# Conformer-style layer with Strassen feed-forwards, chunked delta-rule recurrence, attention and convolution

A Trainium2 kernel in Tile, and a series of changes to it. Each change is traced through the code, then its result is given.

The kernel keeps activations as 128-partition tiles of `N` columns and runs, between two feed-forwards, attention, convolution and recurrent branches in the order given by `PLAN`. For the recurrence, `prep` builds per-chunk tiles (`gr`, `kbt`, `vu`, `ra`, `gc`), and `chunks` walks eight chunks for two tile indices at once while `sample_chunk` closures run beside it. In each chunk TensorE forms values, solved values, state updates and outputs in PSUM banks, ScalarE copies results out to SBUF, and VectorE writes the next state into one of three rotating `self.st` tiles. Each state is block-diagonal, two 64-by-64 head blocks in a 128-by-128 square whose other half is filled with zeros once in `lora`. Waits derived from each tile's reads and writes order the engines, accesses to one bank of a tile are issued in program order, and a few matmuls are marked with `keep_in_program_order`.

## The inputs

The reference program's inputs, by name, type and shape:

~~~text
x_prompt: float32 [1, 512, 1024]
mem_prompt: float32 [1, 256, 1024]
x_sample: float32 [8, 8, 1024]
state_wkv: float32 [1, 8, 8, 64, 64]
state_shift: float32 [1, 8, 1824]
state_conv: float32 [1, 8, 30, 256]
cache_mem_k: float32 [1, 8, 256, 4, 64]
cache_mem_v: float32 [1, 8, 256, 4, 64]
ffn1_norm: float32 [1, 1024]
ffn1_w_up: float32 [1, 1024, 5632]
ffn1_w_down: float32 [1, 2816, 1024]
mix_norm: float32 [1, 1024]
w_in: float32 [1, 1024, 5664]
mu_shift: float32 [1, 1824]
w0: float32 [1, 512]
w_decay_up: float32 [1, 64, 512]
a0: float32 [1, 512]
w_a_up: float32 [1, 64, 512]
w_g_up: float32 [1, 160, 512]
k_k: float32 [1, 512]
k_a: float32 [1, 512]
r_k: float32 [1, 8, 64]
gn_g: float32 [1, 512]
gn_b: float32 [1, 512]
w_rwkv_out: float32 [1, 512, 1024]
glu_b: float32 [1, 512]
conv_w: float32 [1, 31, 256]
conv_b: float32 [1, 256]
conv_ln_g: float32 [1, 256]
conv_ln_b: float32 [1, 256]
w_conv_out: float32 [1, 256, 1024]
w_mem_kv: float32 [1, 1024, 512]
w_xattn_out: float32 [1, 256, 1024]
w_o: float32 [1, 1024, 1024]
ffn2_norm: float32 [1, 1024]
ffn2_w_up: float32 [1, 1024, 5632]
ffn2_w_down: float32 [1, 2816, 1024]
final_norm: float32 [1024]
~~~

## The kernel

This version passes the check below. Parts that the changes do not touch are left out, as marked.

~~~python
from contextlib import ExitStack
import concourse.bass as bass
import concourse.tile as tile
from concourse import mybir
F32 = mybir.dt.float32
F32R = mybir.dt.float32r
AF = mybir.ActivationFunctionType
ALU = mybir.AluOpType
AX = mybir.AxisListType
PSUM = bass.MemoryType.PSUM
DRAM = bass.MemoryType.DRAM
D = 1024
SEQ = 512
NB = 8
TS = 8
N = SEQ + NB * TS
H = N // 2
FF = 2816
NF = FF // 128
FGROUPS = (6, 4, 4, 4, 4)
PLAIN = 5
NORMED = 1
ROOMS = (8, 9, 10, 11, 12, 0, 1, 2, 3, 4, 8, 9, 10, 11, 5, 6, 7, 0, 8, 9, 10, 11)
PLAN = ("A0 P0 I0 Y3 G0 P1 J0 I1 Y3 X1 J1 B0 X3 P2 I2 Y2 X2 P3 J2 X2 I3 C0 Z2 J3 B2 Z4 L0 Z2")
PADN = 8 * 65 + 8 * 9
GRP = 11
NPROB = 36
_COLS = {}
_NCOL = 0
# ... lines 30 to 34 left out
_CC = {"ident": 0, "ones": 128, "bd": 256, "cen": 384, "mp": 512, "ms": 640, "bm": 768, "eye": 776}
_NCC = 776 + GRP * 32
def _q8(t, q):
    return t.rearrange("p (b q) -> p b q", q=q)
class _Builder:
    def __init__(self, tc, a, dbg=None):
        self.tc, self.a, self.nc = tc, a, tc.nc
        self.V, self.A, self.T, self.G = tc.nc.vector, tc.nc.scalar, tc.nc.tensor, tc.nc.gpsimd
        self.dma = tc.nc.sync.dma_start
        self.store = tc.nc.sync.dma_start
        self.made, self.ya = {}, {}
        self.dbg = dbg or (lambda name, t: None)
    def par(self, name, i=0, rows=128):
        c = _COLS[name] + i
        return self.pv[:rows, c:c + 1]
    def con(self, name, w=128):
        return self.cst[:, _CC[name]:_CC[name] + w]
    def weight_pools(self, E=None, raw=0, split=0):
        self.wps, self.wqs, self.nw, self.nq = [self.wp] * 2, [self.wq] * 3, 0, 0
        if E:
            self.wps += [E(self.tc.tile_pool(name="we", bufs=raw, side="right"))] * raw
            self.wqs += [E(self.tc.tile_pool(name="wf", bufs=split, side="right"))] * split
    def wtile(self):
        self.nw += 1
        return self.wps[self.nw % len(self.wps)].tile([128, 1024], F32, name="w")
    def wparts(self):
        self.nq += 1
        return [self.wqs[self.nq % len(self.wqs)].tile([128, 512], F32R, name="w" + t) for t in "hl"]
# ... lines 63 to 72 left out
    def split(self, hi, lo, x):
        self.A.copy(hi, x)
        self.V.tensor_tensor(lo, x, hi.bitcast(F32), ALU.subtract)
    def bank(self, tag="p"):
        return self.ps[tag].tile([128, 512], F32, name=tag, tag=tag)
    def mm3(self, p, w, x, n, h, m=128):
        c = slice(h * H, (h + 1) * H)
        for k in range(n):
            self.mm3k(p, w(0, k * m, (k + 1) * m), w(1, k * m, (k + 1) * m), x[k], c, k, n)
    def mm3k(self, p, wh, wl, x, c, k, n):
        for i, (l, r) in enumerate(((wh, 0), (wh, 1), (wl, 0))):
            self.T.matmul(p, l, x[r][:, c], start=k == 0 and i == 0, stop=k == n - 1 and i == 2)
    def proj(self, src, x, n=8, m=128):
        w = self.wload(src, n * m, 512 // m * m)
        ps = []
        for h in range(2):
            p = self.bank()[:m, :H]
            self.mm3(p, w, x, n, h, m)
            ps.append((slice(h * H, (h + 1) * H), p))
        return ps
    def full(self, tag, *ops):
        for h in range(2):
            c = slice(h * H, (h + 1) * H)
            p = self.bank(tag)[:, :H]
            for i, (l, r) in enumerate(ops):
                self.T.matmul(p, l, r[:, c], start=i == 0, stop=i == len(ops) - 1)
            yield c, p
    def sums(self, tag, ops, sel, c):
        w = sel.shape[1]
        b = self.blocks(c)
        p = self.bank(tag)[:, :len(b) * w]
        for i, (o, _) in enumerate(b):
            for q, t in enumerate(ops):
                self.T.matmul(p[:, i * w:(i + 1) * w], t[:, o:o + 128], sel, start=q == 0, stop=q == len(ops) - 1)
        return p
    def spread(self, tag, r, c=slice(0, N)):
        b = self.blocks(c)
        for i0 in range(0, len(b), 4):
            d = slice(b[i0][0] + b[i0][1], b[i0:i0 + 4][-1][0] + 128)
            p = self.bank(tag)[:, :d.stop - d.start]
            for i, (o, f) in enumerate(b[i0:i0 + 4], i0):
                self.T.matmul(p[:, o + f - d.start:o + 128 - d.start], r[f:, i], self.con("ident")[f:, f:],
                              start=True, stop=True)
            yield d, p
    def heads(self, t, r):
        t = t.rearrange("p (b c) -> p b c", c=64)
        self.A.copy(t, r.unsqueeze(2).broadcast_to([128, 10, 64]))
        return t.rearrange("p (b h) c -> p b (h c)", h=2)
    @staticmethod
    def blocks(c):
        n = (c.stop - c.start) // 128
        b = [(c.start + 128 * i, 0) for i in range(n)]
        if (c.stop - c.start) % 128:
            b.append((c.stop - 128, c.start + 128 * (n + 1) - c.stop))
        return b
    def busy(self, l, r, n):
        p = self.bank()[:, :r.shape[1]]
        for _ in range(n):
            self.tc.keep_in_program_order(self.T.matmul(p, l, r, start=True, stop=True))
    def build(self):
        tc, a = self.tc, self.a
        with ExitStack() as st:
            E = st.enter_context
            cp = E(tc.tile_pool(name="cp", bufs=1))
            self.wp = E(tc.tile_pool(name="wp", bufs=2))
            self.wq = E(tc.tile_pool(name="wq", bufs=3))
            self.xp = E(tc.tile_pool(name="xp", bufs=1))
            dr = E(tc.tile_pool(name="dr", bufs=1, space=DRAM))
            self.dr2 = E(tc.tile_pool(name="dr2", bufs=2, space=DRAM))
            self.pv = cp.tile([128, _NCOL], F32, name="pv")
            self.cst = cp.tile([128, _NCC], F32, name="cst")
            self.eps = cp.tile([128, 2], F32, name="eps")
            self.omu = cp.tile([128, 15], F32, name="omu")
            self.oka = cp.tile([128, 4], F32, name="oka")
            self.d_x1 = [dr.tile([128, N], F32, name=f"d_x1{i}") for i in range(8)]
            self.d_mb = [dr.tile([128, N], F32, name=f"d_mb{i}") for i in range(8)]
            self.d_g0 = [dr.tile([128, N], F32, name=f"d_g0{i}") for i in range(8)]
            self.d_ya = [dr.tile([128, N], F32, name=f"d_ya{i}") for i in range(4)]
            self.d_w = [dr.tile([128, N], F32, name=f"d_w{i}") for i in range(4)]
            self.d_a = [dr.tile([128, N], F32, name=f"d_a{i}") for i in range(4)]
            self.d_gt = [dr.tile([128, N], F32, name=f"d_gt{i}") for i in range(4)]
            s_mem = ExitStack()
            mp = s_mem.enter_context(tc.tile_pool(name="mem", bufs=1))
            with ExitStack() as sf:
                F = sf.enter_context
                self.psum(F, p=8)
                x1p = F(tc.tile_pool(name="x1", bufs=1))
                fp = F(tc.tile_pool(name="f1", bufs=2))
                hp = F(tc.tile_pool(name="h1", bufs=1))
                self.strassen_pools(F)
                self.weight_pools(F, 2, 1)
                x = [x1p.tile([128, N], F32, name=f"x{k}") for k in range(8)]
                idle = fp.tile([128, H], F32, name="m1")[:, :128]
# ... lines 166 to 193 left out
            R = lambda name, bufs=1, st=sr: st.enter_context(tc.tile_pool(name=name, bufs=bufs, side="right"))
# ... lines 195 to 202 left out
            self.b1 = sb.enter_context(tc.tile_pool(name="b1", bufs=1))
            B = lambda name, bufs=1: sl.enter_context(tc.tile_pool(name=name, bufs=bufs))
# ... lines 205 to 209 left out
            for step in PLAN.split():
# ... lines 211 to 230 left out
                else:
                    self.conv(cv, us)
                    s_cv.close()
                    bp = sr.enter_context(tc.tile_pool(name="bp", bufs=1, side="right"))
# ... lines 235 to 241 left out
            x2p = E(tc.tile_pool(name="x2", bufs=1, side="right"))
            x = [x2p.tile([128, N], F32, name=f"x2{k}") for k in range(8)]
            fp = E(tc.tile_pool(name="f2", bufs=2, side="right"))
            with tc.tile_pool(name="mg", bufs=1) as mg, tc.tile_pool(name="mt", bufs=4) as mt:
                self.merge(x, mg, mt)
            sb.close()
            with tc.tile_pool(name="h2", bufs=1) as hp, ExitStack() as sf:
# ... lines 249 to 251 left out
    def padded(t):
        return _q8(t[:, :520], 65), _q8(t[:, 520:592], 9)
    def psum(self, E, **bufs):
        self.ps = {t: E(self.tc.tile_pool(name="ps" + t, bufs=n, space=PSUM)) for t, n in bufs.items()}
    def strassen_pools(self, F):
        self.xe = F(self.tc.tile_pool(name="xe", bufs=1))
        self.sp = F(self.tc.tile_pool(name="sp", bufs=4))
    def xg(self):
        return [[self.xp.tile([128, N], F32R, name=f"x{2 * k + i}") for i in range(2)] for k in range(8)]
    def rstd(self, fp, ss, c):
        q = self.sums("p", [ss], self.con("ones", 1), c)
        t = fp.tile([128, 5], F32, name="rt", bufs=2)[:, :q.shape[1]]
        self.V.tensor_scalar(t, q, 1.0 / D, 1e-6, ALU.mult, ALU.add)
        self.A.activation(t, t, AF.Sqrt)
        self.V.reciprocal(t, t)
        return t
    def rows(self, t, c, r=None):
        for d, p in self.spread("p", t.unsqueeze(2).broadcast_to([128, t.shape[1], 128]), c):
            if r is None:
                return p
            self.A.copy(r[:, d.start - c.start:d.stop - c.start], p)
        return r
    def sumsq(self, fp, ss, x, k, s):
        if k == 0:
            self.A.activation(ss[:, s], x[:, s], AF.Square)
        else:
            sq = fp.tile([128, N], F32, name="t1")
            self.A.activation(sq[:, s], x[:, s], AF.Square)
            self.V.tensor_tensor(ss[:, s], ss[:, s], sq[:, s], ALU.add)
    def operands(self, x, g, r, p):
        V = self.V
        t = self.sp.tile([128, 4, H], F32, name="n", bufs=NORMED)
# ... lines 284 to 286 left out
        two = lambda: self.sp.tile([128, N], F32, name="p").rearrange("p (i c) -> p i c", c=H)
        t13, t24 = two(), two()
        ops = {}
        def part(names, src):
            o = self.xe.tile([128, len(names), 2, H], F32R, name=names[0] + str(p))
            self.split(o[:, :, 0], o[:, :, 1], src)
            ops.update((n, o[:, i]) for i, n in enumerate(names))
# ... lines 294 to 301 left out
    def raws(self, wu, f):
        w = [self.wtile() for _ in range(2)]
        for m in range(2):
            self.dma(w[m], wu[2 * f + m])
        return w
    def strassen(self, fp, w, xs):
        V, A = self.V, self.A
        a11, a12, a21, a22 = (t.rearrange("p (k e c) -> p k e c", e=2, c=128)[:, :, e, :] for t in w for e in range(2))
        def total(u, v):
            s = self.sp.tile([128, N], F32, name="p")[:, :512].rearrange("p (k c) -> p k c", c=128)
            V.tensor_tensor(s, u, v, ALU.add)
            return s
        def product(p, src, b, first):
            hl = self.wparts()
            v = [t.rearrange("p (k c) -> p k c", c=128) for t in hl]
            self.split(v[0], v[1], src)
            for k in range(4):
                c = slice(128 * k, 128 * k + 128)
                for q, (l, o) in enumerate(((0, 0), (0, 1), (1, 0))):
                    self.T.matmul(p, hl[l][:, c], xs[k][b][:, o], start=first and k == 0 and q == 0,
                                  stop=k == 3 and q == 2, skip_group_check=True)
        pa, pb, pc = (self.bank()[:, :H] for _ in range(3))
        m1 = fp.tile([128, H], F32, name="m1")
        t1, t2 = (fp.tile([128, N], F32, name=n) for n in ("t1", "t2"))
# ... lines 326 to 343 left out
    def ffn(self, x, hp, fp, g, wu, wd, done, raw=None, mid=None, kv=()):
        V, A = self.V, self.A
        room = lambda s: [(self.xp if s < 8 else hp).tile([128, N], F32R, name=f"x{2 * s + i}") for i in range(2)]
        xg = self.xg()
        rn = fp.tile([128, N], F32, name="rn", bufs=1)
        c = slice(0, N)
        r = [rn[:, h * H:(h + 1) * H] for h in range(2)]
        for k in range(8):
# ... lines 352 to 355 left out
            if raw:
                if k == 0:
                    pre = [[(slice(h * H, (h + 1) * H), self.bank()[:, :H]) for h in range(2)] for _ in range(3)]
                hl = self.xe.tile([128, 2, 2, H], F32R, name=("t1", "b11")[k // 4] + str(k % 4))
# ... lines 360 to 379 left out
        def plain(f):
            t1, t2 = (fp.tile([128, N], F32, name=n) for n in ("t1", "t2"))
            for i, t in enumerate((t1, t2)):
                for (c, q), ri in zip(up(2 * f + i), r):
                    V.tensor_tensor(t[:, c], q, ri, ALU.mult)
                if i == 0:
                    A.activation(t1, t1, AF.Silu)
            return hidden(f, t1, t2)
        def down(m, h, f0):
            for c, p in self.proj(wd[m, :, f0 * 128:(f0 + len(h)) * 128], h, len(h)):
                V.scalar_tensor_tensor(x[m][:, c], p, 0.5, x[m][:, c], ALU.mult, ALU.add)
        def hidden(f, t1, t2):
            hj = room(ROOMS[f])
            V.tensor_tensor(t2, t2, t1, ALU.mult)
            self.split(hj[0], hj[1], t2)
            return hj
# ... lines 396 to 419 left out
        for m in range(8):
            o = self.xe.tile([128, 2, 2, H], F32R, name=("t1", "b11")[m // 4] + str(m % 4))
# ... lines 422 to 425 left out
        ss = self.sp.tile([128, N], F32, name="p")
# ... lines 427 to 453 left out
    def mem_load(self, mp):
        self.m = [self.xe.tile([128, 2, H], F32R, name=f"b22{k}")[:, :, :256] for k in range(4)]
        self.m += [self.xe.tile([128, 2, 2, H], F32R, name=f"t2{k}")[:, 0, :, :256] for k in range(4)]
# ... lines 457 to 462 left out
        self.kv0 = mp.tile([128, 4, 256], F32, name="kv0")
# ... lines 464 to 487 left out
    def mem_keep(self, kv):
        self.kT = kv.tile([128, 2, 2, 256], F32, name="kT")
        self.vm = kv.tile([128, 2, 256], F32, name="vm")
        self.G.memset(self.kT, 0.0)
        for h in range(2):
            o = slice(64 * h, 64 * h + 64)
            self.A.copy(self.kT[o, :, h, :], self.kv0[o, :2, :])
        self.A.copy(self.vm, self.kv0[:, 2:, :])
    def mix_norm(self, x, fp, s, r):
        if s.start == 0:
            self.xn = self.xg()
        for k in range(8):
            self.dma(self.d_x1[k][:, s], x[k][:, s])
            t = fp.tile([128, N], F32, name="t2")[:, :H]
            self.V.scalar_tensor_tensor(t, x[k][:, s], self.par("gm", k), r, ALU.mult, ALU.mult)
            self.split(self.xn[k][0][:, s], self.xn[k][1][:, s], t)
    def shifted(self, m, out, zp):
        V, A = self.V, self.A
        rows = 96 if m == 14 else 128
        p = self.proj(self.a["w14"] if m == 14 else self.a["win"][m], self.xn, 8, rows)
        self.z.reverse()
        z = self.z[0][:rows]
# ... lines 510 to 515 left out
        t = zp.tile([128, SEQ + 9 * NB], F32, name="zt")[:rows]
        A.activation(t, z[:, :SEQ + 9 * NB], AF.Copy, scale=self.par("mu", m, rows))
        om = self.omu[:rows, m:m + 1]
        V.scalar_tensor_tensor(out[:, :SEQ], z[:, 1:1 + SEQ], om, t[:, :SEQ], ALU.mult, ALU.add)
        V.scalar_tensor_tensor(_q8(out[:, SEQ:], 8), zs[:, :, 1:9], om, _q8(t[:, SEQ:], 9)[:, :, 1:9], ALU.mult, ALU.add)
    def lora(self, lp):
        a = self.a
        self.ssh = lp.tile([128, 15, NB], F32, name="ssh")
        self.sho = lp.tile([128, 15, 9], F32, name="sho")
        self.G.memset(self.sho[:, 14, :], 0.0)
        self.dma(self.ssh, a["ssh"])
        aux = lp.tile([128, 600], F32, name="aux")
        self.t11 = aux[64:96, :N].rearrange("p (h c t) -> p h c t", h=2, c=9)
        self.zz = aux[96:128, :16 * 33].rearrange("p (h c t) -> p h c t", h=2, c=8)
        self.z = [lp.tile([128, SEQ + 81], F32, name=f"z{i}") for i in range(2)]
        self.gi = lp.tile([128, PADN], F32, name="gi")
        self.st = [lp.tile([128, 2, 128], F32, name=f"st{i}") for i in range(3)]
        self.ms = lp.tile([128, NB, 128], F32, name="ms")
        self.ax = lp.tile([128, 9, 64], F32, name="ax")
# ... lines 535 to 539 left out
        for t in self.st + [self.ms, self.ax]:
            self.G.memset(t, 0.0)
        with self.tc.tile_pool(name="lz", bufs=1) as zp:
            self.low_rank(zp)
    def low_rank(self, zp):
        V, A, T, a, b1 = self.V, self.A, self.T, self.a, self.b1
        two = lambda name, n: zp.tile([128, 2, n], F32R, name=name)
        sub = lambda o, x, hi: V.tensor_tensor(o, x, hi.bitcast(F32), ALU.subtract)
        wh, wl, gh, gl = two("wh", 512), zp.tile([128, 512], F32R, name="wl"), two("gh", 512), zp.tile(
            [128, 512], F32R, name="gl")
        xs, lg, gs = two("xs", N), two("lg", N), zp.tile([128, N], F32R, name="gs")
        x = b1.tile([128, N], F32, name="k")
        self.shifted(12, x, b1)
        A.activation(x[:64], x[:64], AF.Tanh)
        for i in range(2):
            o, q = slice(64 * i, 64 * i + 64), slice(64 - 64 * i, 128 - 64 * i)
            A.copy(xs[o, i], x[o])
            sub(xs[q, i], x[o], xs[o, i])
        x = b1.tile([128, N], F32, name="r")
        self.shifted(13, x, b1)
        A.activation(x, x, AF.Sigmoid)
        self.split(lg[:, 0], lg[:, 1], x)
        x = b1.tile([128, N], F32, name="av")[:96]
        self.shifted(14, x, b1)
        A.activation(x, x, AF.Sigmoid)
        A.copy(gs[:96], x)
        sub(gs[32:64], x[32:64], gs[32:64])
        t = b1.tile([128, 1024], F32, name="lt")
        self.dma(t, a["wda"])
        t = t.rearrange("p (i c) -> p i c", i=2)
        A.copy(wh, t)
        for i in range(2):
            o = slice(64 * i, 64 * i + 64)
            sub(wl[o], t[o, i], wh[o, i])
        t = [b1.tile([128, PADN], F32, name=n)[:, :512] for n in ("w", "g")]
        for i in range(2):
            self.dma(t[i], a["wg"][:, 512 * i:512 * i + 512])
            A.copy(gh[:, i], t[i])
        sub(gl, t[0], gh[:, 0])
        sub(gh[64:96, 1], t[1][64:96], gh[64:96, 1])
        def products(*ops):
            for h in range(2):
                c = slice(h * H, (h + 1) * H)
                p = self.bank("g")[:, :H]
                for q, (l, r) in enumerate(ops):
                    T.matmul(p, l, r[:, c], start=q == 0, stop=q == len(ops) - 1)
                yield c, p
        for j in range(4):
            ch = slice(128 * j, 128 * j + 128)
            for i, (par, out, name) in enumerate((("w0", self.d_w, "bv"), ("a0", self.d_a, ("k", "r")[j % 2]))):
                t = b1.tile([128, N], F32, name=name, bufs=2 - i)
                o = slice(64 * i, 64 * i + 64)
                for c, p in products((wh[:, i, ch], xs[:, i]), (wl[o, ch], xs[o, i])):
                    A.activation(t[:, c], p, AF.Sigmoid, bias=self.par(par, j))
                self.store(out[j], t)
            t = b1.tile([128, N], F32, name=("av", "zt")[j % 2])
            for c, p in products((gh[:, 0, ch], lg[:, 0]), (gh[:, 0, ch], lg[:, 1]), (gl[:, ch], lg[:, 0]),
                                 (gh[:96, 1, ch], gs[:96])):
                A.copy(t[:, c], p)
            self.store(self.d_gt[j], t)
    def glu(self, ap, cc):
        V, A, a = self.V, self.A, self.a
        us = []
        self.cs = [cc.tile([128, N], F32, name=f"cc{j}") for j in range(2)]
        for j in range(2):
            up = ap.tile([128, 30 + SEQ], F32, name=f"up{j}")
            ue = ap.tile([128, NB, 38], F32, name=f"ue{j}")
# ... lines 607 to 609 left out
            sg = ap.tile([128, N], F32, name="sg", bufs=2)
# ... lines 611 to 622 left out
    def conv(self, ap, us):
# ... lines 624 to 635 left out
        mean = ap.tile([128, N], F32, name="sg", bufs=2)
# ... lines 637 to 639 left out
        for j in range(2):
            V.tensor_tensor(cs[j], cs[j], mean, ALU.subtract)
            sq.append(ap.tile([128, N], F32, name="sg", bufs=2))
            A.activation(sq[j], cs[j], AF.Square)
        p = self.sums("g", sq, self.con("ones", 1), slice(0, N))
        r = ap.tile([128, 5], F32, name="rt")
# ... lines 646 to 653 left out
    def conv_out(self, bp):
        self.cb = [[bp.tile([128, N], F32R, name=f"cb{j}{i}") for i in "hl"] for j in range(2)]
        for (hi, lo), c in zip(self.cb, self.cs):
            self.split(hi, lo, c)
    def softmax(self, ap, p, s):
        V, A = self.V, self.A
        n = p.shape[1]
        mx = ap.tile([128, 2], F32, name="mx", bufs=2)[:, :n]
        sm = ap.tile([128, 2], F32, name="sm", bufs=2)[:, :n]
# ... lines 663 to 668 left out
    def attention(self, ap, op):
# ... lines 670 to 672 left out
        for j in range(2):
            q.append(ap.tile([128, N], F32, name=f"q{j}"))
            for c, p in self.proj(a["win"][18 + j], self.xn):
                A.copy(q[j][:, c], p)
        self.oc = [[op.tile([128, N], F32R, name=f"oc{j}{i}") for i in "hl"] for j in range(2)]
        for j in range(2):
            for t in range(4):
                ps = self.bank("c").rearrange("p (h m) -> p h m", h=2)
                T.matmul(ps, q[j][:, t * 128:(t + 1) * 128], self.kT[:, j], start=True, stop=True)
                s = ap.tile([128, 2, 256], F32, name="s", bufs=2)
# ... lines 683 to 688 left out
                pt = ap.tile([128, 2, 2, 128], F32, name="pt", bufs=2)
                A.copy(pt, ps.rearrange("p (h m t) -> p h m t", h=2, m=2))
                ps = self.bank("c")[:, :256]
                ot = ap.tile([128, 128], F32, name="ot", bufs=2)
# ... lines 693 to 703 left out
        qs = ap.tile([128, 2, NB, 32], F32, name="qs")
# ... lines 705 to 711 left out
        for g in range(2):
            ps = self.bank("c")[:, :256]
            for b in range(4):
                kc = ap.tile([128, 2, 256], F32, name="kc", bufs=3)
# ... lines 716 to 718 left out
            s = ap.tile([128, 2, 256], F32, name="s", bufs=2)
# ... lines 720 to 724 left out
            pts = ap.tile([128, 256], F32, name="pts")
            A.copy(pts, ps[:, :256])
            for b in range(4):
                vc = ap.tile([128, 2, 256], F32, name="vc", bufs=3)
# ... lines 729 to 742 left out
    def gate(self, pool, n, i):
        g = pool.tile([128, N], F32, name="gate", bufs=2)
        for c, p in self.proj(self.a["win"][20 + 8 * n + i], self.xn):
            self.A.activation(g[:, c], p, AF.Sigmoid)
        return g
    def gated(self, pool, n, wname, y, i, first):
        g = self.gate(pool, n, i)
        for c, p in self.proj(self.a["w" + wname][i], y, 2):
            self.V.tensor_tensor(g[:, c], p, g[:, c], ALU.mult)
        if not first:
            m = pool.tile([128, N], F32, name="gm", bufs=1)
            self.dma(m, self.d_mb[i])
            self.V.tensor_tensor(g, g, m, ALU.add)
        self.store(self.d_mb[i], g)
    def prep(self, j):
# ... lines 758 to 761 left out
        tmp = lambda name, bufs=1: b1.tile([128, N], F32, name=name, bufs=bufs)
        def parts(t, o=0):
            return _q8(t[:, :SEQ], 64), _q8(t[:, SEQ:N], 8)
        k, r, v = tmp("k"), tmp("r"), tmp("v")
        sg = b1.tile([128, 640], F32, name="u1", bufs=2)[:, :N]
        self.dma(sg, self.d_w[j])
        w = b1.tile([128, PADN], F32, name="w")
        g = b1.tile([128, PADN], F32, name="g")
# ... lines 770 to 775 left out
        gc = b2.tile([128, 16], F32, name="gc")
# ... lines 777 to 780 left out
        ra = b2.tile([128, 9, 2, 64], F32, name="ra")
        kb = b1.tile([128, 9, 2, 64], F32, name="kb")
        ra_r = ra[:, 0:8, 0, :], _q8(ra[:, 8, 0, :], 8)
        ra_a = ra[:, 0:8, 1, :], _q8(ra[:, 8, 1, :], 8)
        kb_k = kb[:, 0:8, 0, :], _q8(kb[:, 8, 0, :], 8)
        kb_b = kb[:, 0:8, 1, :], _q8(kb[:, 8, 1, :], 8)
        before = self.padded(g)[0][:, :, 0:64], self.padded(g)[1][:, :, 0:8]
        after = self.padded(g)[0][:, :, 1:65], self.padded(g)[1][:, :, 1:9]
        rafter = self.padded(rg)[0][:, :, 1:65], self.padded(rg)[1][:, :, 1:9]
        self.shifted(4 + j, k, b1)
        sq = b1.tile([128, 640], F32, name="u1", bufs=2)[:, :N]
        A.activation(sq, k, AF.Square, scale=par("kk", j))
        p = self.sums("g", [sq], bd[:, ::64], slice(0, N))
        rt = b1.tile([128, 10], F32, name="rt")
        A.activation(rt, p, AF.Sqrt)
        V.tensor_scalar(rt, rt, 1e-12, None, ALU.max)
        V.reciprocal(rt, rt)
        nr = b1.tile([128, 640], F32, name="u1", bufs=2)[:, :N]
        for c, p in self.spread("g", self.heads(b1.tile([128, 640], F32, name="u1", bufs=2), rt)):
            V.scalar_tensor_tensor(nr[:, c], k[:, c], par("kk", j), p, ALU.mult, ALU.mult)
        for o, x, y in zip(ra_a, parts(nr), before):
            V.scalar_tensor_tensor(o, x, -1.0, y, ALU.mult, ALU.mult)
        V.tensor_tensor(nr, nr, av, ALU.mult)
        for o, x, y in zip(kb_b, parts(nr), rafter):
            V.tensor_tensor(o, x, y, ALU.mult)
        A.activation(av, av, AF.Identity, scale=par("ka", j), bias=self.oka[:, j:j + 1])
        V.tensor_tensor(k, k, av, ALU.mult)
        for o, x, y in zip(kb_k, parts(k), rafter):
            V.tensor_tensor(o, x, y, ALU.mult)
        self.shifted(j, r, b1)
        for o, x, y in zip(ra_r, parts(r), after):
            V.tensor_tensor(o, x, y, ALU.mult)
        V.scalar_tensor_tensor(k, r, par("rk", j), k, ALU.mult, ALU.mult)
        self.shifted(8 + j, v, b1)
        bv = tmp("bv", 2)
        for c, p in self.full("g", (bd, k)):
            V.tensor_tensor(bv[:, c], p, v[:, c], ALU.mult)
        self.dbg(f"v{j}", v)
        self.dbg(f"bv{j}", bv)
        gr = b2.tile([128, 2, 9, 128], F32, name="gr")
        for c in range(0, 9, 4):
            n = min(4, 9 - c)
            m = con("mp" if c < 8 else "ms").unsqueeze(1).broadcast_to([128, n, 128])
            for h in range(2):
                o = slice(64 * h, 64 * h + 64)
                ps = self.bank("g")
                for i in range(n):
                    T.matmul(ps[:, i * 128:(i + 1) * 128], kb[o, c + i].rearrange("p a t -> p (a t)"),
                             ra[o, c + i].rearrange("p a t -> p (a t)"), start=True, stop=True)
                V.tensor_tensor(gr[:, h, c:c + n, :], ps[:, :n * 128].rearrange("p (i t) -> p i t", t=128), m, ALU.mult)
        kbt = b2.tile([128, 9, 128], F32, name="kbt")
        if j % 2 == 0:
            self.vu = self.b3.tile([128, 9, 2, 128], F32, name="vu")
        vu = self.vu[:, :, j % 2, :]
        for c in range(0, 9, 4):
            n = min(4, 9 - c)
            ps = self.bank("g")
            for i in range(n):
                T.transpose(ps[:, i * 128:(i + 1) * 128], kb[:, c + i].rearrange("p a t -> p (a t)"), ident)
            A.copy(kbt[:, c:c + n, :], ps[:, :n * 128].rearrange("p (i t) -> p i t", t=128))
            ps = self.bank("g")
            for i in range(n):
                T.transpose(ps[:64, i * 128:(i + 1) * 128], v[:, (c + i) * 64:(c + i + 1) * 64], ident)
            A.copy(vu[:64, c:c + n, :], ps[:64, :n * 128].rearrange("p (i t) -> p i t", t=128))
        self.made[j] = gr, kbt, vu, ra, gc, bv
    def chains(self, j):
        samples = [s for i in (j, j + 1) for s in self.sample_chunk(i)]
        self.chunks(j, lambda: samples and samples.pop(0)())
        for i in (j, j + 1):
            self.mixed(i)
    def mixed(self, j):
        V, A, T = self.V, self.A, self.T
        con, par, b3 = self.con, self.par, self.b3
        gr, kbt, vu, ra, gc, bv = self.made[j]
        tag = "cg"[j % 2]
        sq, rs = (b3.tile([128, 640], F32, name="u2", bufs=3)[:, :N] for _ in range(2))
        for c0, c1 in ((0, 5), (5, 9)):
            c = slice(64 * c0, 64 * c1)
            p = self.bank(tag)[:, :64 * (c1 - c0)]
            T.matmul(_q8(p, 64), con("cen"), ra[:, c0:c1, 0, :], start=True, stop=True)
            A.copy(rs[:, c], p)
            A.activation(sq[:, c], rs[:, c], AF.Square)
        p = self.sums(tag, [sq], con("bd")[:, ::64], slice(0, N))
        rt = b3.tile([128, 10], F32, name="rt")
        A.activation(rt, p, AF.Sqrt, scale=1.0 / 64, bias=self.eps[:, 0:1])
        V.reciprocal(rt, rt)
        for c, p in self.spread(tag, self.heads(b3.tile([128, 640], F32, name="u2", bufs=3), rt)):
            V.tensor_tensor(rs[:, c], rs[:, c], p, ALU.mult)
        A.activation(rs, rs, AF.Identity, scale=par("gng", j), bias=par("gnb", j))
        V.tensor_tensor(rs, rs, bv, ALU.add)
        gt = b3.tile([128, N], F32, name="gt")
        self.dma(gt, self.d_gt[j])
        V.tensor_tensor(rs, gt, rs, ALU.mult)
        self.dbg(f"ya{j}", rs)
        if j < 2:
            self.store(self.d_ya[j], rs)
        else:
            self.ya[j] = self.room_ya(j)
            self.split(*self.ya[j], rs)
    def room_ya(self, j):
        return [self.b1.tile([128, 640], F32R, name=n, bufs=2)[:, :N] if n == "u1" else self.b1.tile([128, N], F32R, name=n)
                for n in (("k", "r"), ("av", "zt"), ("w", "g"), ("u1", "u1"))[j]]
    def load_ya(self):
        for j in range(2):
            t = self.wtile()[:, :N]
            self.dma(t, self.d_ya[j])
            self.ya[j] = self.room_ya(j)
            self.split(*self.ya[j], t)
    def inverse(self, j):
        V, A = self.V, self.A
        b1, gr = self.b1, self.made[j][0]
        s1 = self.dr2.tile([NPROB, 1024], F32, name="s1")
        s2 = self.dr2.tile([NPROB, 33 * 32], F32, name="s2")
        s3 = self.dr2.tile([18, 32, 33], F32, name="s3")
        np_ = 3 * NPROB
        lt = b1.tile([128, 1024], F32, name="lt")[:np_]
        tt = b1.tile([128, GRP, 32], F32, name="tt")[:np_]
        t2 = b1.tile([128, 368], F32, name="pr")[:np_, :32 * GRP].rearrange("p (t j) -> p t j", j=GRP)
        g18 = gr.rearrange("p h c t -> p (h c) t")
        for b in range(2):
            o = slice(64 + 32 * b, 96 + 32 * b)
# ... lines 902 to 905 left out
        sub = b1.tile([128, 11], F32, name="sub")[:np_]
# ... lines 907 to 910 left out
        for t in [*range(1, 22, 2), *range(23, 32)]:
            m = 2 if t < 22 else 1
            n, e = (t + m - 1) // 3 + 1, t + m
            pr = b1.tile([128, 368], F32, name="pr")[:np_, :n * m * e].rearrange("p (n m e) -> p n m e", n=n, m=m)
            V.tensor_tensor(pr, tt[:, :n, :e].unsqueeze(2).broadcast_to([np_, n, m, e]),
                            l3[:, t:e, :e].unsqueeze(1).broadcast_to([np_, n, m, e]), ALU.mult)
            V.tensor_reduce(tt[:, :n, t:e], pr, op=ALU.add, axis=AX.X)
            if m == 2:
                V.scalar_tensor_tensor(tt[:, :n, t + 1], tt[:, :n, t], sub[:, t // 2:t // 2 + 1], tt[:, :n, t + 1],
                                       ALU.mult, ALU.add)
        A.copy(t2, tt.rearrange("p j t -> p t j"))
        for g in range(3):
# ... lines 923 to 928 left out
    def joined(self, j):
        A, T, gr = self.A, self.T, self.made[j][0]
        t1, zz = self.t11, self.zz
        ps = self.bank("c").rearrange("p (h c t) -> p h c t", h=2, t=32)
        for h in range(2):
            for c in range(8):
                T.matmul(ps[96:128, h, c, :], gr[64:96, h, c, 96:128], t1[:, h, c, :], start=True, stop=True)
        for g in range(3):
            n = min(GRP, 32 - GRP * g)
            A.copy(zz.rearrange("p h c (j g) -> p h c g j", g=3)[:, :, :, g, :n],
                   ps[96:128, :, :, GRP * g:GRP * g + n])
        ps = self.bank("c").rearrange("p (h c t) -> p h c t", h=2, t=32)
        for h in range(2):
            for c in range(8):
                T.matmul(ps[64:96, h, c, :], zz[:, h, c, :32], gr[96:128, h, c, 96:128], start=True, stop=True)
        A.copy(gr[64:96, :, :8, 96:128], ps[64:96])
    def sides(self, j, c, ps, inter):
        T = self.T
        gr, kbt, vu, ra, gc, bv = self.made[j]
        for h in range(2):
            T.matmul(ps[64:, 64 * h:64 * h + 64], gr[:64, h, c, 64:], vu[:64, c, 64 * h:64 * h + 64],
                     start=h == 0 or not inter, stop=not inter)
        for i, (l, r) in enumerate(inter):
            T.matmul(ps[64:, :128], l, r, start=False, stop=i == len(inter) - 1)
        xs = self.b3.tile([128, 128], F32, name="xt")
        self.A.copy(xs[64:], ps[64:, :128])
        return xs
    def solve(self, j, c, ps, xs):
        gr, kbt, vu, ra, gc, bv = self.made[j]
        for h in range(2):
            self.T.matmul(ps[64:, 128 + 64 * h:192 + 64 * h], gr[64:, h, c, 64:], xs[64:, 64 * h:64 * h + 64],
                          start=True, stop=True)
        self.A.copy(vu[64:, c, :], ps[64:, 128:256])
    def outputs(self, j, c, ps, states):
        gr, kbt, vu, ra, gc, bv = self.made[j]
        for h in range(2):
            s = slice(64 * h, 64 * h + 64)
            self.T.matmul(ps[s, 384:448], vu[:, c, s], gr[:, h, c, :64], start=True, stop=not states)
        for i, (t, m) in enumerate(states):
            self.T.matmul(ps[:, 384 + t.start:384 + t.stop], m, ra[:, c, 0, t], start=False, stop=i == len(states) - 1)
        self.A.copy(ra[:, c, 0, :], ps[:, 384:448])
    def chunks(self, j, beside):
        V, A, T = self.V, self.A, self.T
        made = [self.made[j + i] for i in range(2)]
        vb = self.vu
        parts = [(i, h, slice(64 * h, 64 * h + 64)) for i in range(2) for h in range(2)]
        col = lambda o, i, h: slice(o + 128 * i + 64 * h, o + 128 * i + 64 * h + 64)
        def values(c):
            ps = self.bank("c")
            for i, h, s in parts:
                gr, kbt, vu, ra, gc, bv = made[i]
                p = T.matmul(ps[64:, col(0, i, h)], gr[:64, h, c, 64:], vu[:64, c, s], start=i == h == 0, stop=not c,
                             skip_group_check=True)
                if c:
                    self.tc.keep_in_program_order(p)
            return ps
        m, after = None, values(0)
        for c in range(8):
            ps = after
            for i in (1, 0) if c else ():
                p = T.matmul(ps[64:, 128 * i:128 * i + 128], made[i][3][:, c, 1, :], m[:, i, :], start=False, stop=True,
                             skip_group_check=True)
                if i == 0:
                    self.tc.keep_in_program_order(p)
            xs = self.b3.tile([128, 256], F32, name="xs")
            A.copy(xs[64:], ps[64:, :256])
            for i, h, s in parts:
                T.matmul(ps[64:, col(0, i, h)], made[i][0][64:, h, c, 64:], xs[64:, col(0, i, h)], start=True, stop=True)
            A.copy(vb[64:, c].rearrange("p i v -> p (i v)"), ps[64:, :256])
            for i, h, s in parts:
                gr, kbt, vu, ra, gc, bv = made[i]
                T.matmul(ps[s, 256 + 64 * i:320 + 64 * i], kbt[:, c, s], vu[:, c, s], start=True, stop=True)
            mn = self.st[c % 3]
            py = self.bank("g")
            for i in range(2):
                gr, kbt, vu, ra, gc, bv = made[i]
                o = slice(64 * i, 64 * i + 64)
                for h in range(2):
                    s = slice(64 * h, 64 * h + 64)
                    T.matmul(py[s, o], vu[:, c, s], gr[:, h, c, :64], start=True, stop=not c)
                if c:
                    T.matmul(py[:, o], m[:, i], ra[:, c, 0, :], start=False, stop=True)
            if c < 7:
                after = values(c + 1)
            for i in range(2):
                g = made[i][4][:, c:c + 1]
                if c:
                    mg = self.b3.tile([128, 128], F32, name="mg", bufs=2)
                    A.activation(mg, m[:, i], AF.Copy, scale=g)
                for h in range(2):
                    s = slice(64 * h, 64 * h + 64)
                    p = ps[s, 256 + 64 * i:320 + 64 * i]
                    if c:
                        V.scalar_tensor_tensor(mn[s, i, s], p, g[s], mg[s, s], ALU.mult, ALU.add)
                    else:
                        V.tensor_scalar(mn[s, i, s], p, g[s], None, ALU.mult)
            for i in range(2):
                A.copy(made[i][3][:, c, 0, :], py[:, 64 * i:64 * i + 64])
            m = mn
            beside()
        for i in range(2):
            for h in range(2):
                s = slice(64 * h, 64 * h + 64)
                self.store(self.a["wso"][j + i, s], m[s, i, s])
    def sample_chunk(self, j):
        V, A, T = self.V, self.A, self.T
        gr, kbt, vu, ra, gc, bv = self.made[j]
        b3, ms, ax = self.b3, self.ms, self.ax
        halves = [slice(0, 64), slice(64, 128)]
        def first():
            for s in halves:
                self.dma(ms[s, :, s], self.a["wst"][j, s])
            A.copy(_q8(ax.rearrange("p b t -> p (b t)"), 72)[:, :, :8], _q8(ra[:, 8, 1, :], 8))
            first.ps = self.bank("c")
            first.xs = self.sides(j, 8, first.ps, [(ax[:, b, :], ms[:, b, :]) for b in range(NB)])
        def second():
            self.solve(j, 8, first.ps, first.xs)
            self.outputs(j, 8, first.ps, [(slice(8 * b, 8 * b + 8), ms[:, b, :]) for b in range(NB)])
        def third():
            ps = self.bank("c").rearrange("p (b v) -> p b v", v=64)
            for s in halves:
                vx = b3.tile([128, 640], F32, name="u2", bufs=3)[:, :NB * 64].rearrange("p (b v) -> p b v", v=64)
                V.tensor_tensor(vx, vu[:, 8:9, s].broadcast_to([128, NB, 64]),
                                self.con("bm", NB).unsqueeze(2).broadcast_to([128, NB, 64]), ALU.mult)
                T.matmul(ps[s], kbt[:, 8, s], vx, start=True, stop=True)
            for s in halves:
                V.tensor_tensor(ms[s, :, s], ms[s, :, s], ps[s], ALU.add)
                V.tensor_tensor(ms[s, :, s], ms[s, :, s], gc[s, 8:16].unsqueeze(2).broadcast_to([64, NB, 64]), ALU.mult)
                self.store(self.a["wss"][j, s], ms[s, :, s])
        return first, second, third
    def merge(self, x, mg, mt):
# ... lines 1060 to 1062 left out
        for i in range(8):
            g = mt.tile([128, N], F32, name="gate")
            self.dma(g, self.d_g0[i])
            mb = mt.tile([128, N], F32, name="mb")
            self.dma(mb, self.d_mb[i])
            mh.append([mg.tile([128, N], F32R, name=f"m{q}{i}") for q in "hl"])
            if i % 2 == 0:
                w = self.wload(a["wya"][i:i + 2].rearrange("j p c -> p j c"), 1024)
            for h in range(2):
                c = slice(h * H, (h + 1) * H)
                p = self.bank()[:, :H]
                o = i % 2 * 512
                self.mm3(p, lambda q, f, t: w(q, o + f, o + t), ya, 4, h)
                V.tensor_tensor(g[:, c], p, g[:, c], ALU.mult)
                V.tensor_tensor(g[:, c], mb[:, c], g[:, c], ALU.add)
                if i == 7:
                    self.split(mh[i][0][:, c], mh[i][1][:, c], g[:, c])
            if i < 7:
                self.split(mh[i][0], mh[i][1], g)
        for m in range(8):
            x1 = mt.tile([128, N], F32, name="x1")
# ... lines 1084 to 1087 left out
    def final(self, x, fp, s, r, ks=range(8)):
        for k in ks:
            self.V.scalar_tensor_tensor(x[k][:, s], x[k][:, s], self.par("gf", k), r, ALU.mult, ALU.mult)
            (self.nc.scalar.dma_start if s.start and k % 2 else self.dma)(self.a["y"][:, k, s], x[k][:, s])
def _prep(inp):
# ... lines 1093 to 1098 left out
    def chan(t):
        n, c = t.shape
        return np.ascontiguousarray(t.T.reshape(c // 128, 128, n).transpose(1, 0, 2))
    def wt(w, cols=128):
        K, M = w.shape
        return np.ascontiguousarray(
            w.reshape(K // 128, 128, M // cols, cols).transpose(2, 1, 0, 3).reshape(M // cols, 128, K // 128 * cols))
    def vec(v):
        n = v.shape[0]
        if n % 128:
            v = np.concatenate([v, np.zeros(128 - n % 128, v.dtype)])
        return v.reshape(-1, 128).T
# ... lines 1111 to 1162 left out
_OUTS = {
# ... lines 1164 to 1178 left out
def kernel(**inputs):
# ... lines 1180 to 1185 left out
    for n, v in arrays.items():
        a[n] = nc.dram_tensor(n, v.shape, mybir.dt.from_np(v.dtype), kind="ExternalInput").ap()
    for n, s in _OUTS.items():
        a[n] = nc.dram_tensor(n, s, F32, kind="ExternalOutput").ap()
# ... lines 1190 to 1194 left out
~~~

## The check

Each version is built for the chip and then run in the instruction-level simulator with its race detector on. The run must end, and the outputs must be finite and agree with the reference within bounds. A version can fail by a data race (a PSUM bank conflict among them), a semaphore race, a deadlock, NaN or inf, wrong values, a read of memory that it has not written, or a refusal by the build. The simulator fills memory that was never written with NaN and refuses most reads of bytes that still belong to an earlier tile. Tile gives a tile its slot at its first write; tiles of one tag take their slots in the order in which the code first writes them, while other ready work may be reordered; a deadlock over slots is found when the kernel is built.

## Change 1, to the kernel above

~~~diff
--- before.py
+++ after.py
@@ -973,23 +973,16 @@
         vb = self.vu
         parts = [(i, h, slice(64 * h, 64 * h + 64)) for i in range(2) for h in range(2)]
         col = lambda o, i, h: slice(o + 128 * i + 64 * h, o + 128 * i + 64 * h + 64)
-        def values(c):
+        m = None
+        for c in range(8):
             ps = self.bank("c")
             for i, h, s in parts:
                 gr, kbt, vu, ra, gc, bv = made[i]
-                p = T.matmul(ps[64:, col(0, i, h)], gr[:64, h, c, 64:], vu[:64, c, s], start=i == h == 0, stop=not c,
-                             skip_group_check=True)
-                if c:
-                    self.tc.keep_in_program_order(p)
-            return ps
-        m, after = None, values(0)
-        for c in range(8):
-            ps = after
-            for i in (1, 0) if c else ():
-                p = T.matmul(ps[64:, 128 * i:128 * i + 128], made[i][3][:, c, 1, :], m[:, i, :], start=False, stop=True,
-                             skip_group_check=True)
-                if i == 0:
-                    self.tc.keep_in_program_order(p)
+                T.matmul(ps[64:, col(0, i, h)], gr[:64, h, c, 64:], vu[:64, c, s], start=i == h == 0, stop=not c,
+                         skip_group_check=True)
+            for i in range(2) if c else []:
+                T.matmul(ps[64:, 128 * i:128 * i + 128], made[i][3][:, c, 1, :], m[:, i, :], start=False, stop=True,
+                         skip_group_check=True)
             xs = self.b3.tile([128, 256], F32, name="xs")
             A.copy(xs[64:], ps[64:, :256])
             for i, h, s in parts:
@@ -999,17 +992,6 @@
                 gr, kbt, vu, ra, gc, bv = made[i]
                 T.matmul(ps[s, 256 + 64 * i:320 + 64 * i], kbt[:, c, s], vu[:, c, s], start=True, stop=True)
             mn = self.st[c % 3]
-            py = self.bank("g")
-            for i in range(2):
-                gr, kbt, vu, ra, gc, bv = made[i]
-                o = slice(64 * i, 64 * i + 64)
-                for h in range(2):
-                    s = slice(64 * h, 64 * h + 64)
-                    T.matmul(py[s, o], vu[:, c, s], gr[:, h, c, :64], start=True, stop=not c)
-                if c:
-                    T.matmul(py[:, o], m[:, i], ra[:, c, 0, :], start=False, stop=True)
-            if c < 7:
-                after = values(c + 1)
             for i in range(2):
                 g = made[i][4][:, c:c + 1]
                 if c:
@@ -1023,7 +1005,14 @@
                     else:
                         V.tensor_scalar(mn[s, i, s], p, g[s], None, ALU.mult)
             for i in range(2):
-                A.copy(made[i][3][:, c, 0, :], py[:, 64 * i:64 * i + 64])
+                gr, kbt, vu, ra, gc, bv = made[i]
+                o = slice(384 + 64 * i, 448 + 64 * i)
+                for h in range(2):
+                    s = slice(64 * h, 64 * h + 64)
+                    T.matmul(ps[s, o], vu[:, c, s], gr[:, h, c, :64], start=True, stop=not c)
+                if c:
+                    T.matmul(ps[:, o], m[:, i], ra[:, c, 0, :], start=False, stop=True)
+                A.copy(ra[:, c, 0, :], ps[:, o])
             m = mn
             beside()
         for i in range(2):
~~~

The change drops the early `values(c + 1)` pass, issues each chunk's value matmuls at the top of its own iteration, and forms the outputs in columns 384:512 of `ps` instead of `py`. Two things are to be checked: whether every `start=True` into `ps` clears written-bits only where no sum is still open, and whether each `A.copy` into `ra[:, c, 0, :]` follows every matmul reading the old contents.

The first value matmul (`start=i == h == 0`) clears the bits of its bank on partitions 64 to 127. The other three overwrite clear columns, and the two state matmuls add to columns 0:256. `A.copy(xs[64:], ps[64:, :256])` takes these sums before the solve matmuls restart those columns; the solve matmuls and those into 256:384 are single products. The Trainium skill's PSUM page says a start clears bits, not data, on the quadrants it writes. The output start for `h == 0` covers partitions 0 to 63 and that for `h == 1` covers 64 to 127, so both halves of `o` keep their bits for the full-height matmul. The starts for `i == 1` follow the last term of `i == 0`.

Old `ra[:, c, 0, :]` is read in `prep` by the matmuls that form `gr`, and here by `T.matmul(ps[:, o], m[:, i], ra[:, c, 0, :], start=False, stop=True)`. State matmuls read index 1, other bytes. The `A.copy` reads `ps[:, o]`, which needs both that matmul and `gr`, so every reader is finished when the copy overwrites the slice.

Verdict: it passes the check.

Result: the version passed the check.

## Change 2, to the kernel above

~~~diff
--- before.py
+++ after.py
@@ -537,7 +537,7 @@
         self.G.memset(self.gi, 0.0)
         for t in self.padded(self.gi):
             self.G.memset(t[:, :, 0:1], 1.0)
-        for t in self.st + [self.ms, self.ax]:
+        for t in [self.ms, self.ax]:
             self.G.memset(t, 0.0)
         with self.tc.tile_pool(name="lz", bufs=1) as zp:
             self.low_rank(zp)
~~~

The change leaves the three `self.st` tiles out of the loop that fills tiles with zeros, while `self.ms` and `self.ax` are still filled. Two things are to be checked: whether every element of `m[:, i]` that the matmuls in `chunks` read has been written beforehand, and whether the `A.activation` into `mg` reads only written elements of `m[:, i]`.

`mn = self.st[c % 3]` is written in `chunks` only at `mn[s, i, s]`, which for each `i` is rows 0:64 with columns 0:64 and rows 64:128 with columns 64:128. That is 8192 of the 16384 elements of `m[:, i]`. The only writer of the other 8192 was the zero fill. At `c == 0` nothing reads `m`. At `c == 1`, `m` is `self.st[0]`, and `T.matmul(ps[64:, 128 * i:128 * i + 128], made[i][3][:, c, 1, :], m[:, i, :]` streams all 128 partitions and all 128 columns. Half of that operand holds whatever lay at those addresses, an earlier tile's bytes or NaN, and the check refuses such a read. A chip would go wrong too: the off-diagonal rows of one head are summed into the value columns of the other.

`A.activation(mg, m[:, i], AF.Copy, scale=g)` reads the same square, so it also touches the 8192 unwritten elements. Only `mg[s, s]` is used afterwards, so this read breaks the simulator's rule alone. The tile `self.st[0]` is read unwritten in the second chunk.

Verdict: it reads memory that it has not written, or goes out of bounds.

Result: the version read memory that it had not written, or went out of bounds.

~~~text
RuntimeError: Attempt to read data for sbuf tensor st0_5314 (id: 781) accessed memory that's potentially conflicting with
  - x21_4376 (line 346, 
~~~

## Change 3, on top of change 1

~~~diff
--- before.py
+++ after.py
@@ -529,7 +529,7 @@
         self.zz = aux[96:128, :16 * 33].rearrange("p (h c t) -> p h c t", h=2, c=8)
         self.z = [lp.tile([128, SEQ + 81], F32, name=f"z{i}") for i in range(2)]
         self.gi = lp.tile([128, PADN], F32, name="gi")
-        self.st = [lp.tile([128, 2, 128], F32, name=f"st{i}") for i in range(3)]
+        self.st = [lp.tile([128, 2, 64], F32, name=f"st{i}") for i in range(3)]
         self.ms = lp.tile([128, NB, 128], F32, name="ms")
         self.ax = lp.tile([128, 9, 64], F32, name="ax")
         for t in self.z:
@@ -537,7 +537,7 @@
         self.G.memset(self.gi, 0.0)
         for t in self.padded(self.gi):
             self.G.memset(t[:, :, 0:1], 1.0)
-        for t in self.st + [self.ms, self.ax]:
+        for t in [self.ms, self.ax]:
             self.G.memset(t, 0.0)
         with self.tc.tile_pool(name="lz", bufs=1) as zp:
             self.low_rank(zp)
@@ -980,8 +980,8 @@
                 gr, kbt, vu, ra, gc, bv = made[i]
                 T.matmul(ps[64:, col(0, i, h)], gr[:64, h, c, 64:], vu[:64, c, s], start=i == h == 0, stop=not c,
                          skip_group_check=True)
-            for i in range(2) if c else []:
-                T.matmul(ps[64:, 128 * i:128 * i + 128], made[i][3][:, c, 1, :], m[:, i, :], start=False, stop=True,
+            for i, h, s in parts if c else []:
+                T.matmul(ps[64:, col(0, i, h)], made[i][3][s, c, 1, :], m[s, i, :], start=False, stop=True,
                          skip_group_check=True)
             xs = self.b3.tile([128, 256], F32, name="xs")
             A.copy(xs[64:], ps[64:, :256])
@@ -994,31 +994,25 @@
             mn = self.st[c % 3]
             for i in range(2):
                 g = made[i][4][:, c:c + 1]
+                p = ps[:, 256 + 64 * i:320 + 64 * i]
                 if c:
-                    mg = self.b3.tile([128, 128], F32, name="mg", bufs=2)
+                    mg = self.b3.tile([128, 64], F32, name="mg", bufs=2)
                     A.activation(mg, m[:, i], AF.Copy, scale=g)
-                for h in range(2):
-                    s = slice(64 * h, 64 * h + 64)
-                    p = ps[s, 256 + 64 * i:320 + 64 * i]
-                    if c:
-                        V.scalar_tensor_tensor(mn[s, i, s], p, g[s], mg[s, s], ALU.mult, ALU.add)
-                    else:
-                        V.tensor_scalar(mn[s, i, s], p, g[s], None, ALU.mult)
+                    V.scalar_tensor_tensor(mn[:, i], p, g, mg, ALU.mult, ALU.add)
+                else:
+                    V.tensor_scalar(mn[:, i], p, g, None, ALU.mult)
+            for i, h, s in parts:
+                gr, kbt, vu, ra, gc, bv = made[i]
+                p = ps[s, 384 + 64 * i:448 + 64 * i]
+                T.matmul(p, vu[:, c, s], gr[:, h, c, :64], start=True, stop=not c, skip_group_check=True)
+                if c:
+                    T.matmul(p, m[s, i, :], ra[s, c, 0, :], start=False, stop=True, skip_group_check=True)
             for i in range(2):
-                gr, kbt, vu, ra, gc, bv = made[i]
-                o = slice(384 + 64 * i, 448 + 64 * i)
-                for h in range(2):
-                    s = slice(64 * h, 64 * h + 64)
-                    T.matmul(ps[s, o], vu[:, c, s], gr[:, h, c, :64], start=True, stop=not c)
-                if c:
-                    T.matmul(ps[:, o], m[:, i], ra[:, c, 0, :], start=False, stop=True)
-                A.copy(ra[:, c, 0, :], ps[:, o])
+                A.copy(made[i][3][:, c, 0, :], ps[:, 384 + 64 * i:448 + 64 * i])
             m = mn
             beside()
         for i in range(2):
-            for h in range(2):
-                s = slice(64 * h, 64 * h + 64)
-                self.store(self.a["wso"][j + i, s], m[s, i, s])
+            self.store(self.a["wso"][j + i], m[:, i, :])
     def sample_chunk(self, j):
         V, A, T = self.V, self.A, self.T
         gr, kbt, vu, ra, gc, bv = self.made[j]
~~~

The change stores each state in `self.st` as two stacked 64-column head blocks, drops its zero fill, and splits the state matmuls by head. Two things are to be checked: whether every element of the narrower `self.st` tiles is written before any instruction reads it, and whether the per-head matmuls into `ps` add onto the right open sums, given the written-bits each `start=True` clears.

Each narrower tile holds 128 by 2 by 64 elements. In chunk `c` two VectorE instructions write `mn[:, 0]` and `mn[:, 1]`, each 128 by 64, which is the whole tile; `m` is read only from chunk `c + 1` or by the final store. No element is read unwritten, although the zero fill is gone.

In `ps`, the value matmul with `i == h == 0` clears the bits on partitions 64 to 127, and the four value matmuls set those of columns 0:256. Each state matmul names the matching `col(0, i, h)`, so by the bits it would add to its own sum. Its operands, however, are now `made[i][3][s, c, 1, :]` and `m[s, i, :]`: 64 rows starting at partition 0 for `h == 0` and at 64 for `h == 1`. Both write `ps[64:, ...]`, 64 columns each, in one bank.

At `c == 1` the pair for `i == 0` stands back to back, and one VectorE write produced both halves of `m[:, 0]`, so the second needs no further wait. The Trainium skill's PSUM page says different row tiles of one tiling mode must not write one bank and quadrant unsynchronised: that raises a collision. These two writes race.

Verdict: it fails with a data race.

Result: the version failed with a data race.

~~~text
PsumBankConflict: PSUM bank conflict (core 0): PE WRITE(c_7909) and the earlier PE WRITE(c_7909) both use PSUM bank 7, partitions 64-95, and nothing orders them: the earlier instruction is PE instruction #4934 and engine PE is only synchronized with PE instructions through #4929. PSUM collision: two Tensor Engine matmuls from different row tiles (stationary operands at SBUF partitions 0 and 64, tiling mode 64x64) write the same PSUM bank quadrant (partitions 64-127 and 64-127) without ordering. The PE array runs different row tiles of one tiling mode concurrently; on trn2 this is NRT error 1004 (PSUM_COLLISION) at 4 or more fp32 columns per matmul and silently wrong sums at 1-2 columns. Order the two with a semaphore wait, or put them on different banks. (neuron-cc's scheduler fences such pairs, in a pass concourse does not run; Tile serializes the accesses to each PSUM bank.)
[cut]
~~~

## Change 4, on top of change 1

~~~diff
--- before.py
+++ after.py
@@ -529,7 +529,7 @@
         self.zz = aux[96:128, :16 * 33].rearrange("p (h c t) -> p h c t", h=2, c=8)
         self.z = [lp.tile([128, SEQ + 81], F32, name=f"z{i}") for i in range(2)]
         self.gi = lp.tile([128, PADN], F32, name="gi")
-        self.st = [lp.tile([128, 2, 128], F32, name=f"st{i}") for i in range(3)]
+        self.st = [lp.tile([128, 2, 64], F32, name=f"st{i}") for i in range(3)]
         self.ms = lp.tile([128, NB, 128], F32, name="ms")
         self.ax = lp.tile([128, 9, 64], F32, name="ax")
         for t in self.z:
@@ -980,8 +980,8 @@
                 gr, kbt, vu, ra, gc, bv = made[i]
                 T.matmul(ps[64:, col(0, i, h)], gr[:64, h, c, 64:], vu[:64, c, s], start=i == h == 0, stop=not c,
                          skip_group_check=True)
-            for i in range(2) if c else []:
-                T.matmul(ps[64:, 128 * i:128 * i + 128], made[i][3][:, c, 1, :], m[:, i, :], start=False, stop=True,
+            for i, h, s in parts if c else []:
+                T.matmul(ps[64:, col(0, i, h)], made[i][3][s, c, 1, :], m[s, i, :], start=False, stop=True,
                          skip_group_check=True)
             xs = self.b3.tile([128, 256], F32, name="xs")
             A.copy(xs[64:], ps[64:, :256])
@@ -994,31 +994,25 @@
             mn = self.st[c % 3]
             for i in range(2):
                 g = made[i][4][:, c:c + 1]
+                p = ps[:, 256 + 64 * i:320 + 64 * i]
                 if c:
-                    mg = self.b3.tile([128, 128], F32, name="mg", bufs=2)
+                    mg = self.b3.tile([128, 64], F32, name="mg", bufs=2)
                     A.activation(mg, m[:, i], AF.Copy, scale=g)
-                for h in range(2):
-                    s = slice(64 * h, 64 * h + 64)
-                    p = ps[s, 256 + 64 * i:320 + 64 * i]
-                    if c:
-                        V.scalar_tensor_tensor(mn[s, i, s], p, g[s], mg[s, s], ALU.mult, ALU.add)
-                    else:
-                        V.tensor_scalar(mn[s, i, s], p, g[s], None, ALU.mult)
+                    V.scalar_tensor_tensor(mn[:, i], p, g, mg, ALU.mult, ALU.add)
+                else:
+                    V.tensor_scalar(mn[:, i], p, g, None, ALU.mult)
+            for i, h, s in parts:
+                gr, kbt, vu, ra, gc, bv = made[i]
+                p = ps[s, 384 + 64 * i:448 + 64 * i]
+                T.matmul(p, vu[:, c, s], gr[:, h, c, :64], start=True, stop=not c, skip_group_check=True)
+                if c:
+                    T.matmul(p, m[s, i, :], ra[s, c, 0, :], start=False, stop=True, skip_group_check=True)
             for i in range(2):
-                gr, kbt, vu, ra, gc, bv = made[i]
-                o = slice(384 + 64 * i, 448 + 64 * i)
-                for h in range(2):
-                    s = slice(64 * h, 64 * h + 64)
-                    T.matmul(ps[s, o], vu[:, c, s], gr[:, h, c, :64], start=True, stop=not c)
-                if c:
-                    T.matmul(ps[:, o], m[:, i], ra[:, c, 0, :], start=False, stop=True)
-                A.copy(ra[:, c, 0, :], ps[:, o])
+                A.copy(made[i][3][:, c, 0, :], ps[:, 384 + 64 * i:448 + 64 * i])
             m = mn
             beside()
         for i in range(2):
-            for h in range(2):
-                s = slice(64 * h, 64 * h + 64)
-                self.store(self.a["wso"][j + i, s], m[s, i, s])
+            self.store(self.a["wso"][j + i], m[:, i, :])
     def sample_chunk(self, j):
         V, A, T = self.V, self.A, self.T
         gr, kbt, vu, ra, gc, bv = self.made[j]
~~~

The change stores each state in `self.st` as two stacked 64-column head blocks, still zero-filled, and splits the state and output matmuls by head. Two things are to be checked: whether the per-head matmuls on `m[s, i, :]` accumulate onto sums in `ps` whose written-bits are still set, and whether the full-height writes to `mn[:, i]` give each head its own rows of `ps`, `g` and `mg`.

Of the value matmuls only the one with `i == h == 0` starts, clearing the bits of the bank on partitions 64 to 127; the four value matmuls then set those of columns 0:256. The state matmuls use the same `col(0, i, h)` with `start=False`, so the bits call for an add. The output pairs use rows `s` of columns 384:512, where each `start=True` precedes its own add and the other head lies in other quadrants.

The update matmuls put head `h` in rows `s` of `ps[:, 256 + 64 * i:320 + 64 * i]`. `g` is one value per partition and `mg` is `m[:, i]` scaled row by row, so `mn[:, i]` keeps each head in its own rows.

What decides is the array. `made[i][3][s, c, 1, :]` is a 64-row stationary operand at partition 0 for `h == 0` and at 64 for `h == 1`, and both write 64 columns of `ps[64:, ...]`. At `c == 1`, `i == 0`, both halves of `m[:, 0]` come from one VectorE write, so no wait separates the pair. By the Trainium skill's PSUM page, unsynchronised different row tiles of one tiling mode on one bank and quadrant collide; the two writes race.

Verdict: it fails with a data race.

Result: the version failed with a data race.

~~~text
PsumBankConflict: PSUM bank conflict (core 0): PE WRITE(c_7912) and the earlier PE WRITE(c_7912) both use PSUM bank 7, partitions 64-95, and nothing orders them: the earlier instruction is PE instruction #4934 and engine PE is only synchronized with PE instructions through #4929. PSUM collision: two Tensor Engine matmuls from different row tiles (stationary operands at SBUF partitions 0 and 64, tiling mode 64x64) write the same PSUM bank quadrant (partitions 64-127 and 64-127) without ordering. The PE array runs different row tiles of one tiling mode concurrently; on trn2 this is NRT error 1004 (PSUM_COLLISION) at 4 or more fp32 columns per matmul and silently wrong sums at 1-2 columns. Order the two with a semaphore wait, or put them on different banks. (neuron-cc's scheduler fences such pairs, in a pass concourse does not run; Tile serializes the accesses to each PSUM bank.)
[cut]
~~~
